# A change to a kernel

A Trainium2 kernel in raw Bass. Each change is traced through the code before it is run; then its result is given, and at the end why.

## The inputs

From the reference program:

~~~python
D_MODEL = 1024
BATCH = 1
SEQ = 256
DEPTH = 2
A_HEADS = 4
A_KEY_DIM = 128
A_VAL_DIM = 128
A_KEY_WIDTH = A_HEADS * A_KEY_DIM
A_WIDTH = A_HEADS * A_VAL_DIM
HGRN_CHUNK = 64
B_WIDTH = D_MODEL - A_WIDTH
B_BLOCKS = 8
B_BLOCK_DIM = B_WIDTH // B_BLOCKS
B_CONV = 4
RG_C = 8.0
C_HEADS = 16
C_HEAD_DIM = D_MODEL // C_HEADS
Q_BLOCK = 128
D_FF = 2816
FFN_CONV = 3
EPS = 1e-6
N_EVEN = (DEPTH + 1) // 2
N_ODD = DEPTH // 2
EVEN_SIZES = (A_KEY_WIDTH, A_KEY_WIDTH, A_WIDTH, A_WIDTH, B_WIDTH, B_WIDTH)
EVEN_IN = sum(EVEN_SIZES)
ODD_SIZES = (D_MODEL, D_MODEL, D_MODEL, C_HEADS)
ODD_IN = sum(ODD_SIZES)
CTX_LEN = 256
GRID_W = 64
NORM_EPS = 1e-6
HY_WIDTH = 1024
HY_SHORT = 3
HY_EMB = 33
HY_BANDS = (HY_EMB - 1) // 2
HY_HIDDEN = 64
HY_TARGET = 1e-2
HY_SHORT_DECAY_PCT = 0.3
HY_LONG_DECAY_PCT = 1.5
ATT_HEADS = 8
ATT_KV_HEADS = 2
HEAD_DIM = 128
ATT_WIDTH = ATT_HEADS * HEAD_DIM
ROPE_THETA = 10000.0
EVEN_MIX = HY_WIDTH + ATT_WIDTH
EVEN_IN_2 = sum(EVEN_SPLITS)
ML_V = 256
def setup_inputs(seed=0):
    out = dict(first_inputs(seed))
    for name, value in second_inputs(seed + 1).items():
        if name != "x":
            out[name + "_2"] = value
    return out
def setup_inputs(seed=0):
    import zlib
    import numpy as np
    out = dict(_drawn_inputs(seed))
    spreads = {}
    factors = {'hgrn_lb_logits': 8.0,
     'rg_ba': 8.0,
     'rg_bx': 8.0,
     'ffn_conv_b': 4.518,
     'b_mod_2': 2.692,
     'g_pre_2': 5.813,
     'g_post_2': 7.382,
     'e_conv_b_2': 8.0,
     'e_filt_freq_2': 8.0,
     'e_q_norm_2': 8.0,
     'e_k_norm_2': 8.0,
     'o_conv_b_2': 200.0,
     'o_head_norm_2': 139.481}
    for name, (base, spread) in spreads.items():
        noise = np.random.default_rng([zlib.crc32(name.encode()), seed]).standard_normal(out[name].shape)
        drawn = base * np.exp(spread * noise) if base else spread * noise
        out[name] = jnp.asarray(drawn.astype(out[name].dtype))
    for name, factor in factors.items():
        out[name] = (out[name] * factor).astype(out[name].dtype)
    return out
~~~

## The kernel

This version passes the check below. Parts that the changes do not touch are left out, as marked.

~~~python
from contextlib import ExitStack
import itertools
import math
import numpy as np
import concourse.bass as bass
from concourse import mybir
F32 = mybir.dt.float32
F32R = mybir.dt.float32r
ALU = mybir.AluOpType
ACT = mybir.ActivationFunctionType
AXX = mybir.AxisListType.X
EPS = 1e-6
# ... lines 13 to 25 left out
    at, out = 0, {}
# ... lines 27 to 30 left out
def const_layout():
    sizes = [("ident", 128), ("ones", 256), ("cols", 8), ("perm", 128), ("cos", 256), ("sin", 256), ("trif", 128),
             ("trib", 128), ("dft", 1024), ("idft", 1024)]
    at, out = 0, {}
# ... lines 35 to 38 left out
class Signal:
    def __init__(self, sem):
        self.sem, self.n, self.value = sem, 0, {}
    def done(self, *name):
        self.n += 1
        self.mark(*name)
        return self.sem, 1
# ... lines 46 to 48 left out
    def at(self, *name):
        return self.sem, self.value.get(name, 0)
    def last(self):
        return self.sem, self.n
class Engine:
    def __init__(self, e, signal):
        self.e, self.mine, self.waited = e, signal, {}
        self.done, self.mark, self.last = signal.done, signal.mark, signal.last
    def wait_ge(self, sem, value):
        if value > self.waited.get(sem.name, 0):
            self.waited[sem.name] = value
            self.e.wait_ge(sem, value)
class Counting:
    def then_inc(self, sem, n):
        return self
# ... lines 64 to 68 left out
class Ring:
    def __init__(self, tiles):
        self.tiles, self.n, self.holder, self.place, self.freed, self.held = tiles, 0, {}, {}, {}, set()
    def take(self, eng, *name):
        while self.n % len(self.tiles) in self.held:
            self.n += 1
        i = self.n % len(self.tiles)
        self.n += 1
        if i in self.holder:
            for sem, value in self.freed.get(self.holder[i], {}).values():
                eng.wait_ge(sem, value)
        self.holder[i] = name
        self.place[name] = i
        return self.tiles[i]
# ... lines 83 to 88 left out
    def of(self, *name):
        return self.tiles[self.place.get(name, 0)]
    def free(self, eng, *name):
        self.freed.setdefault(name, {})[eng.mine.sem.name] = eng.last()
class Stream:
    def __init__(self):
        self.plan, self.split, self.first, self.last = [], [], {}, {}
    def start(self):
        self.plan = []
    def tile(self, split, name, k, m, n=1):
        t = len(self.plan)
        c, o = t // TPC, t % TPC
        if c == len(self.split):
            self.split.append(split)
# ... lines 103 to 108 left out
        self.last[label] = (len(self.plan) - 1) // TPC
    def opens(self, *label):
        return self.first.get(label, 0)
    def chunk(self, *label):
        return self.last.get(label, 0)
def rounds(phases):
    out, live = [], []
    for i, n in enumerate(list(phases) + [0] * max(phases)):
        live.insert(0, [i, 0, n])
        for u in live:
            if u[1] < u[2]:
                out.append((u[0], u[1]))
# ... lines 121 to 134 left out
class Kernel:
    def __init__(self, nc, ctx, dram):
        def sb(name, *shape, dt=F32):
            return ctx.enter_context(nc.sbuf_tensor(name, [128, *shape], dt))
        def sem(name):
            return ctx.enter_context(nc.semaphore(name))
# ... lines 141 to 146 left out
        self.SM, self.MODB, self.AR = sb("SM", 320), sb("MODB", 208), sb("AR", NA)
        self.NS = sb("NS", 80)
        self.PSUM = [ctx.enter_context(nc.psum_tensor(f"PS{i}", [128, 512], F32)) for i in range(8)]
        self.PE, self.ACT = Signal(sem("pe_done")), Signal(sem("act_done"))
        self.DVE, self.POOL = Signal(sem("dve_done")), Signal(sem("pool_done"))
        self.s_w = [sem(f"weights_in{i}") for i in range(RAW)]
        self.s_cs, self.s_cs2, self.s_pr, self.s_gain = sem("consts_in"), sem("tables_in"), sem("params_in"), sem("gain_in")
        self.s_ng = sem("norm_gains_in")
# ... lines 155 to 160 stand in the diff
        self.ident, self.ones = self.C("ident"), self.C("ones")[:, 0:128]
        a = self.COFF["cols"][0]
        self.c_eps, self.c_even, self.c_odd, self.c_m0 = (self.CS[:, a + i:a + i + 1] for i in range(4))
        self.c_sum4 = self.CS[:, a + 4:a + 8]
        self.MODC, self.MC, self.SCC = self.MODB[:, 0:96], self.MODB[:, 96:160], self.MODB[:, 160:208]
        self.ws, self.side = Stream(), Stream()
        tmp = [t[:, :] for t in self.T]
        self.ps = Ring([b[:, :] for b in self.PSUM])
# ... lines 169 to 182 left out
    def ring(self, name, tiles):
        if name not in self.own:
            self.own[name] = Ring(tiles)
            self.rings.append(self.own[name])
# ... lines 187 to 196 left out
    def C(self, name, rows=128):
        a, n = self.COFF[name]
        return self.CS[0:rows, a:a + n]
# ... lines 200 to 202 left out
    def view(self, off, *shape):
        assert off + int(np.prod(shape)) <= NA, (off, shape)
        return shaped(self.AR, off, *shape)
# ... lines 206 to 238 left out
def pools_chunk(k):
    return k.ws.opens("odd2", "gate", 0)
# ... lines 241 to 262 left out
        for sem, value in ready(i):
# ... lines 264 to 276 left out
        for sem, value in ready(i):
# ... lines 278 to 291 left out
STAGES = ["even", "ffn0", "fox", "ffn1", "even2", "odd2"]
# ... lines 293 to 308 left out
def summed(k, s, kind, tb):
    by_dve = kind == "p" and (tb == 3 if s == "odd2" else s in SEAM_BANKS and tb < 2)
# ... lines 311 to 349 left out
def diagonal_dve(k, dve, s, tb, dg):
    dve.wait_ge(k.s_cs, 16)
    dve.wait_ge(*k.DVE.at(s, "p", tb, "r"))
    dve.e.tensor_scalar(dg, k.ident, stat(k, s, "p", tb)[3], None, ALU.mult).then_inc(*dve.done(s, "diag", "p", tb))
def turn_pe(k, pe, s, q, i, n, dg, take=True):
    b = k.ps.take(pe, s, "turned", q, i) if take else k.ps.of(s, "turned", q, i)
    pe.wait_ge(*k.DVE.at(s, "diag", "p", 2 * q + n))
# ... lines 357 to 360 left out
def high_act(k, act, s, q, j, hi, gain, shift=None):
# ... lines 362 to 369 left out
    else:
        act.wait_ge(*k.DVE.at(s, "shifted", q, j))
        act.e.activation(hi, k.whole(s, q).of(s, q, j), ACT.Copy).then_inc(*act.done(s, "hh", q, j))
# ... lines 373 to 418 left out
class Seam:
    def __init__(self, s, t, gain, shift=None, diag=None, hh=None, q=0):
        self.s, self.t, self.gain, self.shift, self.diag, self.hh, self.q = s, t, gain, shift, diag, hh, q
    def opens(self, k):
        return k.ws.opens(self.t, *{"even": ("f", 0), "fox": ("fc",), "even2": ("x1", 0), "odd2": ("gate", 0)}.get(
            self.t, ("up", 0)))
# ... lines 425 to 428 left out
def seam_act(k, act, m):
# ... lines 430 to 436 left out
    if m.s:
# ... lines 438 to 446 left out
        if m.t:
            cast_to(k, act, m.opens(k))
# ... lines 449 to 455 left out
    if m.t:
        cast_to(k, act, m.opens(k) + (not m.shift))
        for n, j in enumerate(TURNS):
# ... lines 459 to 462 left out
            if n == 3:
                cast_to(k, act, m.opens(k) + 1)
def seam_dve(k, dve, m, gain=0, rows=None):
    first, second = 2 * m.q, 2 * m.q + 1
    def gained(tb, h):
        dve.wait_ge(*k.ACT.at(m.s, "o", tb, "ss", h))
        gained_dve(k, dve, m.s, tb, h, k.ps.of(m.s, "out", tb, h), rows[h] if rows else k.T[4 + h][:, :])
        k.ps.free(dve, m.s, "out", tb, h)
    if m.s:
# ... lines 472 to 484 left out
        if m.t:
            root_dve(k, dve, m.t, "p", first)
            diagonal_dve(k, dve, m.t, first, m.diag[0])
# ... lines 488 to 493 left out
    elif m.t:
        mean_dve(k, dve, m.t, "p", first)
        root_dve(k, dve, m.t, "p", first)
        diagonal_dve(k, dve, m.t, first, m.diag[0])
    if m.t:
        mean_dve(k, dve, m.t, "p", second)
        root_dve(k, dve, m.t, "p", second)
        diagonal_dve(k, dve, m.t, second, m.diag[1])
        rest_to(k, dve, m.opens(k))
        for n, j in enumerate(TURNS):
# ... lines 504 to 509 left out
            if n == (3 if m.shift else 7):
                rest_to(k, dve, m.opens(k) + 1)
# ... lines 512 to 516 left out
def seam_pe(k, pe, m):
    banks = SEAM_BANKS.get(m.t, ()) if m.s else ()
    chunks = [4 * g + i for b in banks for g in MOD_BANKS[b] for i in range(4)]
    for n in range(2):
        for u in chunks[6:] if n else chunks[:6]:
            mod_pe(k, pe, u)
        for i in range(4):
            turn_pe(k, pe, m.t, m.q, i, n, m.diag[n], n == 0)
# ... lines 525 to 527 left out
def out_pe(k, pe, s, name, ks, kt, lhs, ready, tile=lambda i: i):
# ... lines 529 to 533 left out
    for i in ks:
# ... lines 535 to 544 left out
        else:
            late.append(i)
# ... lines 547 to 623 left out
def mod_turn_pe(k, pe, bank):
    pe.wait_ge(k.s_cs, 16)
    pe.wait_ge(*k.DVE.at("modrow", bank))
    rows, b = k.modrow[bank > 4], k.ps.of("mod", bank)
    for p in range(len(MOD_BANKS[bank])):
        for f in range(2):
            c = 256 * p + 4 * f
            mm = pe.e.matmul(b[:, c:c + 4], rows.of(bank)[:, 256 * p + 128 * f:256 * p + 128 * f + 128], k.c_sum4, start=True,
                             stop=True)
    mm.then_inc(*pe.done("modt", bank))
    rows.free(pe, bank)
# ... lines 635 to 664 left out
def gate_rows_pe(k, pe, l, q):
    pe.wait_ge(*k.DVE.at("gates", l))
    for h in range(2):
        b = k.ps.take(pe, "gaterow", l, q, h)
        for j in range(4):
            c = 32 * l + 16 + 2 * (4 * h + j) + q
            mm = pe.e.matmul(b[:, 128 * j:128 * j + 128], k.MC[:, c:c + 1].to_broadcast([128, 128]), k.ident, start=True,
                             stop=True)
        mm.then_inc(*pe.done("gaterow", l, q, h))
def gate_rows_act(k, act, l, q, dst):
    for h in range(2):
        act.wait_ge(*k.PE.at("gaterow", l, q, h))
        act.e.activation(dst[:, half(h)], k.ps.of("gaterow", l, q, h), ACT.Copy).then_inc(*act.done("gaterow", l, q))
# ... lines 678 to 681 left out
def seams(k):
    hh, hh2 = k.rview(8192, 8, 256), k.rview(0, 8, 512)
    def diag(*at):
# ... lines 685 to 691 left out
    return {"even": Seam(None, "even", gain(0), None, diag(4096, 5120), hh),
            "ffn0": Seam("even", "ffn0", gain(16), None, diag(8192, 9216), hh),
            "fox": Seam("ffn0", "fox", gain(32), None, diag(11392, 12416), hh),
            "ffn1": Seam("fox", "ffn1", gain(48), None, diag(8448, 9472), hh),
            "even2": Seam("ffn1", "even2", gain2(0, 0), shift(0, 0), diag(11392, 12416), hh2),
            "ctx": Seam(None, "even2", gain2(0, 1), shift(0, 1), diag(11392, 12416), hh2, 1),
            "odd2": [Seam("even2", "odd2", gain2(1, q), shift(1, q), diag(*((8192, 9216), (4096, 5120))[q]), hh2, q) for q in range(2)],
            "end": Seam("odd2", None, None)}
def gains_sp(k, sp, n):
    if n:
        sp.wait_ge(*k.DVE.at(("even", "ffn0", "fox")[n - 1], "x", 1, 1))
    else:
        sp.wait_ge(*k.DVE.at("even", "gated", 3))
    for h in range(2):
        sp.e.dma_start(k.T[4 + h][:, :], k.gains[n, :, half(h)]).then_inc(k.s_gain, 16)
# ... lines 707 to 711 left out
    b, act_ = k.ps.of(s, "ss")[:, 0:256], act.e.activation
    r, q = k.rb.take(act, s, "r")[:, 0:256], k.vv.take(act, s, "v")[:, 0:256]
    act.wait_ge(*k.PE.at(s, "ss"))
    act_(r, b, ACT.Ln, bias=k.c_eps, scale=1.0 / 128).then_inc(*act.done())
    act.wait_ge(*act.last())
    act_(r, r, ACT.Exp, scale=-0.5).then_inc(*act.done())
# ... lines 718 to 729 left out
        view = k.view
# ... lines 731 to 738 left out
        self.R, self.I = (k.X[:, 2 + i, :].rearrange("p (j t) -> p j t", j=4) for i in range(2))
# ... lines 740 to 748 left out
def even_pe(k, pe):
    L, s = Even(k), "even"
# ... lines 751 to 756 left out
    def head(h, p):
        if p == 0:
# ... lines 759 to 767 left out
            for i in range(2):
                t = pe.e.transpose(kt[:, 128 * i:128 * i + 128], L.E3[:, h, 128 * i:128 * i + 128], k.ident)
# ... lines 770 to 796 left out
    for kind in "fxq":
# ... lines 798 to 806 left out
    for kind in "gy":
# ... lines 808 to 812 left out
    for kind, n, p in EVEN_STEPS:
# ... lines 814 to 818 left out
def even_act(k, act):
    L, s, act_ = Even(k), "even", act.e.activation
    act.e.preload_act_table_set(LNEXP)
    seam_act(k, act, seams(k)[s])
    cast_to(k, act, k.ws.opens(s, "f", 0) + 2)
# ... lines 824 to 826 left out
    act_(L.sa, L.sa, ACT.Exp, scale=-1.0).then_inc(*act.done(s, "lam"))
# ... lines 828 to 834 left out
    def scores(h):
        act.wait_ge(*k.PE.at(s, "score", h))
        act.wait_ge(*k.DVE.at(s, "zero"))
        for i in range(2):
            for u in range(2):
                r = slice(64 * u, 64 * u + 64)
                act_(L.SC[r, h, i, r], k.ps.of(s, "score", h)[r, 128 * i + 64 * u:128 * i + 64 * u + 64], ACT.Copy).then_inc(
# ... lines 842 to 878 left out
    v0 = k.ws.opens(s, "v", 0)
# ... lines 880 to 888 left out
    def high(j):
        act.wait_ge(*k.DVE.at(s, "rgout", j))
        act_(L.Y[0][:, 4 + j, :], L.I[:, j, :], ACT.Copy).then_inc(*act.done(s, "yh", 4 + j))
    high(0)
    for n in range(2):
        act.wait_ge(*k.PE.at(s, "v", n))
        act_(L.V[:, n, :], k.ps.of(s, "v", n), ACT.Copy).then_inc(*act.done(s, "v", n))
# ... lines 896 to 899 left out
    for kind, h, p in EVEN_STEPS:
# ... lines 901 to 904 left out
        elif kind == "h" and p == 2:
            act.wait_ge(*k.PE.at(s, "o", h))
            act_(L.OH[h], k.ps.of(s, "o", h)[:, 0:256], ACT.Copy).then_inc(*act.done(s, "o", h))
# ... lines 908 to 913 left out
        elif kind == "h" and p == 4:
            act.wait_ge(*k.DVE.at(s, "gated", h))
            act_(L.Y[0][:, h, :], L.OH[h], ACT.Copy).then_inc(*act.done(s, "yh", h))
# ... lines 917 to 940 left out
def even_dve(k, dve):
    L, s, v = Even(k), "even", dve.e
# ... lines 943 to 945 left out
    rest_to(k, dve, k.ws.opens(s, "f", 0) + 2)
# ... lines 947 to 1023 left out
    v0 = k.ws.opens(s, "v", 0)
# ... lines 1025 to 1058 left out
    for kind, h, p in EVEN_STEPS:
# ... lines 1060 to 1092 left out
    L, s = Even(k), "even"
# ... lines 1094 to 1129 left out
def ffn_pe(k, pe, l):
    L = Ffn(k, l)
# ... lines 1132 to 1139 left out
    for j in range(22):
# ... lines 1141 to 1158 left out
        if ffn_ctx(l, j) is not None and ffn_ctx(l, j) >= 0:
            m = seams(k)["ctx"]
            for n in range(2):
                turn_pe(k, pe, m.t, 1, ffn_ctx(l, j), n, m.diag[n], n == 0)
# ... lines 1163 to 1165 left out
def ffn_act(k, act, l):
    L, act_ = Ffn(k, l), act.e.activation
# ... lines 1168 to 1171 left out
    for j, p in FFN_STEPS:
# ... lines 1173 to 1196 left out
        else:
            hi, lo = L.hid.take(act, s, j)
            act.wait_ge(*k.POOL.at(s, "gated", j))
            act_(hi, L.GV.of(s, j), ACT.Copy).then_inc(*act.done(s, "yh", j))
# ... lines 1201 to 1215 left out
def ctx_dve(k, dve):
# ... lines 1217 to 1219 left out
    for n in range(2):
        root_dve(k, dve, m.t, "p", 2 + n)
        diagonal_dve(k, dve, m.t, 2 + n, m.diag[n])
# ... lines 1223 to 1234 left out
    L, v = Ffn(k, l), dve.e
# ... lines 1236 to 1279 left out
    L = Ffn(k, l)
# ... lines 1281 to 1297 left out
        view = k.view
# ... lines 1299 to 1314 left out
def sums_sp(k, sp, j):
    L, s = Fox(k), "fox"
    sp.wait_ge(*k.DVE.at(s, "sums"))
    sp.wait_ge(*k.POOL.at(s, "ones"))
    sp.wait_ge(*k.PE.at(s, "S", 2 * j - 3, 1))
    for n, (r, rk, rq) in enumerate(HEAD_ROWS):
        Q, K = L.QK[j % 2][n]
        g = 2 * j + n
        sp.e.dma_start(K[rk:rk + 1, :], L.Lb[g:g + 1, :]).then_inc(k.s_sums[j % 2], 16)
        sp.e.dma_start(Q[rq:rq + 1, :], L.Lb[g:g + 1, :]).then_inc(k.s_sums[j % 2], 16)
def fox_pe(k, pe):
    L, s = Fox(k), "fox"
# ... lines 1327 to 1336 left out
    for h, p in FOX_STEPS:
# ... lines 1338 to 1353 left out
        elif p == 2:
            for i in range(2):
                b = k.ps.take(pe, s, "T", h, i)
                pe.wait_ge(*k.DVE.at(s, "p", h, i))
                for n in range(i + 1):
                    c = slice(128 * n, 128 * n + 128)
                    t = pe.e.transpose(b[:, c], L.PP.of(s, "p", h, i)[:, c], k.ident)
                t.then_inc(*pe.done(s, "T", h, i))
                L.PP.free(pe, s, "p", h, i)
        elif p == 3 and par:
# ... lines 1364 to 1369 left out
            for n, cols, keys in ((0, slice(0, 256), slice(0, 256)), (1, slice(128, 256), slice(256, 384))):
                for g in (h - 1, h):
                    r = slice(64 * (g % 2), 64 * (g % 2) + 64)
                    mm = pe.e.matmul(b[r, cols], L.V[:, n, 64 * g:64 * g + 64], L.PT[g % 4][:, keys], start=n == 0,
# ... lines 1374 to 1376 left out
def fox_act(k, act):
    L, s, act_ = Fox(k), "fox", act.e.activation
# ... lines 1379 to 1385 left out
    act_(L.La, L.La, ACT.Exp, scale=-1.0).then_inc(*act.done(s, "gate"))
    for c in range(2):
        cast_to(k, act, k.ws.chunk(s, "v", c, 0) + 2)
        for n in range(2):
            act.wait_ge(*k.PE.at(s, "v", c, n))
            act_(L.V[:, n, 512 * c:512 * c + 512], k.ps.of(s, "v", c, n), ACT.Copy).then_inc(*act.done(s, "v", c, n))
            k.ps.free(act, s, "v", c, n)
    for h, p in FOX_STEPS:
# ... lines 1394 to 1398 left out
        elif p == 0:
# ... lines 1400 to 1403 left out
            for n, (r, rk, rq) in enumerate(HEAD_ROWS):
                act_(L.QK[j % 2][n][1][r], k.ps.of(s, "kp", j)[r, 0:256], ACT.Copy).then_inc(*act.done(s, "k", j))
            k.ps.free(act, s, "kp", j)
        elif p == 1:
            for qb in range(2):
                end = 128 * (qb + 1)
                nm, su, rs = stats(k, 2 * h + qb)
                x = L.PP.of(s, "p", h, qb)
                act.wait_ge(*k.DVE.at(s, "max", h, qb))
                act_(x[:, 0:end], x[:, 0:end], ACT.Exp, bias=nm, scale=-1.0, accum_out=su).then_inc(
                    *act.done(s, "exp", h, qb))
        elif p == 2:
            pt = L.PT[h % 4]
            for i in range(2):
# ... lines 1418 to 1420 left out
                act_(pt[:, end - 128:2 * end - 128], k.ps.of(s, "T", h, i)[:, 0:end], ACT.Copy).then_inc(
                    *act.done(s, "T", h, i))
                k.ps.free(act, s, "T", h, i)
        elif p == 3 and par:
            act.wait_ge(*k.DVE.at(s, "y", j))
            act_(L.Y[0][:, j, :], L.YS[j % 3], ACT.Copy).then_inc(*act.done(s, "yh", j))
# ... lines 1427 to 1429 left out
def fox_dve(k, dve):
    L, s, v = Fox(k), "fox", dve.e
# ... lines 1432 to 1443 left out
    for c in range(2):
        mod_turn_dve(k, dve, SEAM_BANKS[s][c])
        c0 = k.ws.opens(s, "v", c, 0)
# ... lines 1447 to 1450 left out
    for h, p in FOX_STEPS:
# ... lines 1452 to 1465 left out
        elif p == 1:
            for qb in range(2):
                end = 128 * (qb + 1)
                nm, su, rs = stats(k, 2 * h + qb)
                x = L.PP.take(dve, s, "p", h, qb)[:, 0:end]
                dve.wait_ge(*k.PE.at(s, "S", h, qb))
                v.tensor_tensor_reduce(x, k.ps.of(s, "S", h, qb)[:, 0:end], L.MASK[:, 256 - end:256], 1.0, 3e38, ALU.add,
                                       ALU.min, nm).then_inc(*dve.done(s, "max", h, qb))
                k.ps.free(dve, s, "S", h, qb)
            for qb in range(2):
                nm, su, rs = stats(k, 2 * h + qb)
# ... lines 1477 to 1491 left out
    L, s = Fox(k), "fox"
# ... lines 1493 to 1511 left out
        view, tmp = k.view, [t[:, :] for t in k.T]
# ... lines 1513 to 1524 left out
        self.last = k.ws.chunk("even2", "cv", 7)
# ... lines 1526 to 1548 left out
        kind, i, p = steps[n]
# ... lines 1550 to 1562 left out
    L, L2 = Ffn(k, 1), Even2(k)
# ... lines 1564 to 1575 left out
    L, s = Even2(k), "even2"
# ... lines 1577 to 1586 left out
        pe.e.matmul(b, k.ones, L.mags(c, 0)[0], start=True, stop=True).then_inc(*pe.done(s, "norm", c))
# ... lines 1588 to 1597 left out
def filter_act(k, act, c, p):
    L, s = Even2(k), "even2"
# ... lines 1600 to 1603 left out
    if p == 2:
        act.wait_ge(*k.PE.at(s, "norm", c))
        act.wait_ge(*k.DVE.at(s, "hf", c - 1, 3))
        act.e.activation(L.NI, k.ps.of(s, "norm", c), ACT.Copy).then_inc(*act.done(s, "norm", c))
# ... lines 1608 to 1611 left out
    L, s, v = Even2(k), "even2", dve.e
# ... lines 1613 to 1640 left out
    L, s = Even2(k), "even2"
# ... lines 1642 to 1657 left out
        now, last, nxt, prv = d[:, :, 1:256], x[:, :, 0:255], d[:, :, 0:255], x[:, :, 1:256]
    else:
        now, last, nxt, prv = dst[:, 1:256], b[:, 0:255], dst[:, 0:255], b[:, 1:256]
# ... lines 1661 to 1668 left out
    act.e.activation(x, k.ps.of(s, kind, j), ACT.Tanh, scale=0.5).then_inc(*act.done(s, kind, j))
# ... lines 1670 to 1678 left out
def split_act(k, act, s, kind, j, hi, src, ready):
    act.wait_ge(*ready)
    act.e.activation(hi, src, ACT.Copy).then_inc(*act.done(s, kind, j, "yh"))
# ... lines 1682 to 1684 left out
def turn_unit_pe(k, pe, L, u):
    q, c = SPEC_UNITS[u]
    for tb in range(2):
        b = k.ps.take(pe, "even2", "gt", u, tb)
        c0 = 256 * q + 128 * tb
        for jj in range(4):
            pe.wait_ge(*k.DVE.at("even2", "g", 4 * c + jj))
            t = pe.e.transpose(b[:, 128 * jj:128 * jj + 128], L.G[:, 4 * c + jj, c0:c0 + 128], k.ident)
        t.then_inc(*pe.done("even2", "gt", u, tb))
def turn_unit_act(k, act, L, u):
# ... lines 1695 to 1698 left out
    for tb in range(2):
        act.wait_ge(*k.PE.at("even2", "gt", u, tb))
        act.e.activation(L.turned(k, u)[0][:, tb, :], k.ps.of("even2", "gt", u, tb), ACT.Copy).then_inc(
# ... lines 1702 to 1709 left out
def even2_pe(k, pe):
    L, s = Even2(k), "even2"
# ... lines 1712 to 1723 left out
    for u, p in SPEC_STEPS:
# ... lines 1725 to 1737 left out
        else:
            rows = [L.SPC.of(s, q, c, 0, 0), L.SPC.of(s, q, c, 1, 0), L.SPC.of(s, q, c, 0, 1), L.C1.of(s, q, c, 1, 1)]
            pe.wait_ge(*k.DVE.at(s, "spec", q, c))
            for jj in range(4):
                b = k.ps.take(pe, s, "y", q, 4 * c + jj)
                for f in range(4):
                    mm = pe.e.matmul(b[:, 0:256], rows[f][:, 128 * jj:128 * jj + 128], L.idft(f), start=f == 0, stop=f == 3)
# ... lines 1745 to 1749 left out
    for kind, i, p in ATT_STEPS:
        if kind in "kq" and p == 0:
# ... lines 1752 to 1771 left out
        elif kind in "kq":
# ... lines 1773 to 1789 left out
        elif p == 1:
            h, q = i // 2, i % 2
            nk = 4 if q == 0 else 2
            for qb in range(2):
                b = k.ps.take(pe, s, "T", i, qb)
                pe.wait_ge(*k.DVE.at(s, "p", i, qb))
                for n in range(nk):
                    c = slice(128 * n, 128 * n + 128)
                    t = pe.e.transpose(b[:, c], k.at2.of(s, "p", i, qb)[:, c], k.ident)
# ... lines 1799 to 1833 left out
def last_tokens_pe(k, pe, label, name, kt, m, lhs, order, ready):
# ... lines 1835 to 1843 left out
    for n in order:
        for i in range(2, kt):
            if n == order[0]:
                w.append(weights(k, pe, True, name, i, m, 4))
# ... lines 1848 to 1861 left out
def even2_act(k, act):
    L, s, act_ = Even2(k), "even2", act.e.activation
    for j in range(8):
# ... lines 1865 to 1868 left out
        if j == 7:
            act.wait_ge(*k.PE.at("weights", before(k, L.last + 1)))
            act_(L.place(k, L.last + 1)[0], k.C("dft"), ACT.Copy).then_inc(*act.done(s, "table"))
# ... lines 1872 to 1880 left out
    for kind, i, p in ATT_STEPS:
# ... lines 1882 to 1894 left out
        elif kind == "k" and p == 0:
# ... lines 1896 to 1899 left out
            act_(dst, k.ps.of(s, kind, i), ACT.Copy).then_inc(*act.done(s, kind, i))
# ... lines 1901 to 1905 left out
        elif kind == "v":
            cast_to(k, act, k.ws.chunk(s, "v", 0) + 2)
            for n in range(4):
                act.wait_ge(*k.PE.at(s, "v", n))
                act_(L.VT[:, n, :], k.ps.of(s, "v", n)[:, 0:256], ACT.Copy).then_inc(*act.done(s, "v", n))
# ... lines 1911 to 1917 left out
        elif kind == "a" and p == 0:
            nk = 4 if i % 2 == 0 else 2
            for qb in range(2):
                nm, su, rs = stats(k, 2 * i + qb)
# ... lines 1922 to 1924 left out
                act_(x[:, 0:128 * nk], k.ps.of(s, "S", i, qb)[:, 0:128 * nk], ACT.Exp, bias=nm,
                     scale=query_columns(k, i // 2)[2][:, n:n + 1], accum_out=su).then_inc(*act.done(s, "exp", i, qb))
                k.ps.free(act, s, "S", i, qb)
        elif kind == "a" and p == 3 and i % 2:
            h, q = i // 2, i % 2
            act.wait_ge(*k.PE.at(s, "o", i))
            act_(L.Q[:, h, 256 * q:256 * q + 256], k.ps.of(s, "o", i)[:, 0:256], ACT.Copy).then_inc(*act.done(s, "o", i))
            k.ps.free(act, s, "o", i)
        elif kind == "a" and p == 1:
# ... lines 1934 to 1936 left out
            act_(L.PT[(2 * i + 1) % 6][:, 0:128 * nk], k.ps.of(s, "T", i, 1)[:, 0:128 * nk],
                 ACT.Copy).then_inc(*act.done(s, "T", i, 1))
# ... lines 1939 to 1941 left out
    for h in range(2):
        tokens_ahead(k, act, (s, "half", h), cast_to)
        for n in range(4):
            act.wait_ge(*k.PE.at(s, "half", h, n))
            act_(L.MIX[:, n, half(h)], k.ps.of(s, "half", h, n), ACT.Copy).then_inc(*act.done(s, "half", h, n))
# ... lines 1947 to 1959 left out
    lat, ctx = seams(k)["odd2"]
# ... lines 1961 to 1963 left out
    def taken_in(tb, h):
        x_ready(k, act, s, tb, h)
        squares_act(k, act, "odd2", "p", tb, h, k.X[:, tb, half(h)])
# ... lines 1967 to 1976 left out
    root_act(k, act, "odd2", "p", 2)
    taken_in(3, 0)
    root_act(k, act, "odd2", "p", 3)
    cast_to(k, act, ctx.opens(k))
    mixed(0, 1)
    for i, j in enumerate(TURNS):
        high(ctx, j)
        if i == 1:
            cast_to(k, act, ctx.opens(k) + 1)
# ... lines 1986 to 1989 left out
        elif i == 4:
            cast_to(k, act, ctx.opens(k) + 2)
    for tb in (0, 1):
        taken_in(tb, 0)
        taken_in(tb, 1)
        root_act(k, act, "odd2", "p", tb)
    for j in TURNS:
        high_shifted_act(k, act, "odd2", 0, j, lat.high(j), lat.gain(j), lat.shift(j))
    cast_to(k, act, k.ws.opens("odd2", "v", 0, 0))
def tokens_ahead(k, eng, label, split):
    for c in range(k.ws.opens(*label, 0), k.ws.chunk(*label, 0) + 1):
        split(k, eng, c + 2)
def even2_dve(k, dve):
    L, s, v = Even2(k), "even2", dve.e
# ... lines 2004 to 2054 left out
    for kind, i, p in ATT_STEPS:
        if kind in "kq":
            dst = (L.KR if kind == "k" else L.Q)[:, i, :]
        if kind in "kq" and p == 0:
# ... lines 2059 to 2113 left out
        elif p == 0:
            nk = 4 if i % 2 == 0 else 2
            for qb in range(2):
                nm, su, rs = stats(k, 2 * i + qb)
                dve.wait_ge(*k.PE.at(s, "S", i, qb))
                v.tensor_reduce(nm, k.ps.of(s, "S", i, qb)[:, 0:128 * nk], AXX, ALU.max, negate=True).then_inc(*dve.done())
# ... lines 2120 to 2122 left out
                v.tensor_tensor(nm, nm, query_columns(k, i // 2)[2][:, n:n + 1], ALU.mult).then_inc(
                    *dve.done(s, "max", i, qb))
            for qb in range(2):
                nm, su, rs = stats(k, 2 * i + qb)
# ... lines 2127 to 2183 left out
    lat, ctx = seams(k)["odd2"]
    def turned_by(tb):
        root_dve(k, dve, "odd2", "p", tb)
        diagonal_dve(k, dve, "odd2", tb, (lat, ctx)[tb // 2].diag[tb % 2])
# ... lines 2188 to 2196 left out
    mean_dve(k, dve, "odd2", "p", 2)
# ... lines 2198 to 2201 left out
    squares_dve(k, dve, "odd2", 3)
    turned_by(2)
    mean_dve(k, dve, "odd2", "p", 3)
# ... lines 2205 to 2207 left out
    for i, j in enumerate(TURNS):
        whole_dve(k, dve, "odd2", 1, j, ctx.gain(j), ctx.shift(j))
# ... lines 2210 to 2212 left out
        elif i == 3:
            rest_to(k, dve, ctx.opens(k) + 1)
        elif i == 5:
            rest_to(k, dve, ctx.opens(k) + 2)
# ... lines 2217 to 2220 left out
    for tb in (0, 1):
        mean_dve(k, dve, "odd2", "p", tb)
        turned_by(tb)
    for j in TURNS:
        low_shifted_dve(k, dve, "odd2", 0, j, lat.low(j), lat.gain(j))
    rest_to(k, dve, k.ws.opens("odd2", "v", 0, 0))
    mod_row_dve(k, dve, 7)
def even2_pool(k, pool):
    L, s = Even2(k), "even2"
    for kind, i, p in ATT_STEPS:
# ... lines 2231 to 2234 left out
    lat, ctx = seams(k)["odd2"]
# ... lines 2236 to 2245 left out
    for i, j in enumerate(TURNS):
        low_of_whole(k, pool, "odd2", 1, j, ctx.high(j), ctx.low(j))
# ... lines 2248 to 2251 left out
class Odd2:
    def __init__(self, k):
        view, SM = k.view, k.SM
        self.VTall = view(0, 16, 257)
        self.VT = [view(2056 * i, 4, 514) for i in range(2)]
        self.NM = view(4112, 2, 256)
        self.LI, self.LF, self.LB, self.LM = (view(5136 + 1024 * i, 2, 512) for i in range(4))
        self.AN, self.GI, self.GF = view(9232, 2, 512), view(10256, 512), view(10768, 512)
        self.EM = view(10256, 2, 256)
        self.a1, self.a2, self.AC = view(11280, 512), view(11792, 512), SM[:, 256:320]
# ... lines 2262 to 2268 stand in the diff
        self.junk = k.ring("o2junk", [k.T[4][:, 256 * i:256 * i + 256] for i in range(2)])
        self.EMC = SM[:, 0:32]
        self.HH, self.Y = k.rview(0, 8, 512), k.rview(8192, 16, 256)
    def value(self, h, n):
        return self.VT[h // 2 % 2][:, n, 257 * (h % 2):257 * (h % 2) + 257]
# ... lines 2274 to 2279 stand in the diff
def norm_columns(k, j):
    return [k.SM[:, 160 + 32 * (j % 2) + 4 * i:164 + 32 * (j % 2) + 4 * i] for i in range(5)]
ODD2_STEPS = [(h, p) for r in range(12) for h, p in ((r - 3, 4), (r - 3, 3), (r - 3, 6), (r - 2, 2), (r - 4, 5), (r - 1, 1),
                                                        (r, 0)) if 0 <= h < 8 and (p < 5 or h % 2) and (h, p) != (7, 5)]
ODD2_STEPS.remove((2, 0))
ODD2_STEPS.insert(ODD2_STEPS.index((1, 0)) + 1, (2, 0))
R8 = slice(0, 8)
# ... lines 2287 to 2293 left out
def early_pe(k, pe, s, name, hl, ready):
    for kind, h, m in EARLY:
# ... lines 2296 to 2298 left out
    for n, i in enumerate(TURNS):
        for kind, h, m in EARLY:
            w, end = weights(k, pe, True, name, i, m)
            k.late[kind, h].append((w, end))
# ... lines 2303 to 2305 left out
    for kind, h, m in EARLY:
# ... lines 2307 to 2309 left out
        for sem, value in ready(i):
            pe.wait_ge(sem, value)
        for kind, h, m in EARLY:
# ... lines 2313 to 2320 left out
def odd2_pe(k, pe):
    L, s = Odd2(k), "odd2"
# ... lines 2323 to 2344 left out
    def columns_of_rows():
        b = k.ps.take(pe, s, "cols")
        pe.wait_ge(*k.DVE.at(s, "em", 1))
        for d in range(2):
            for n in range(4):
                c = 8 * (4 * d + n)
                pe.e.transpose(b[:, c:c + 8], L.AN[R8, d, 128 * n:128 * n + 128], k.ident[R8, R8])
            for qb in range(2):
# ... lines 2353 to 2363 stand in the diff
        pe.wait_ge(*k.POOL.at(s, "wc", h, d))
        for qb in range(2):
            b = k.ps.take(pe, s, "num", h, d, qb)[:, 0:257]
            blocks_seen = seen(d, qb)
            for n in blocks_seen:
                mm = pe.e.matmul(b, L.WW[d][:, n, 128 * qb:128 * qb + 128], L.value(h, n), start=n == 2,
                                 stop=n == blocks_seen[-1])
            mm.then_inc(*pe.done(s, "num", h, d, qb))
    def feats(j):
        for n in range(2):
            b = k.ps.take(pe, s, "feats", j, n)
            for qb in range(2):
                pe.wait_ge(*k.DVE.at(s, "gated", j, n, qb))
                for vb in range(2):
                    c = 256 * n + 128 * vb
                    t = pe.e.transpose(b[:, 256 * vb + 128 * qb:256 * vb + 128 * qb + 128],
                                       L.HS[j % 2][:, qb, c:c + 128], k.ident)
            t.then_inc(*pe.done(s, "feats", j, n))
    for h, p in ODD2_STEPS:
# ... lines 2383 to 2388 left out
            if h == 0:
                columns_of_rows()
        elif p == 1:
            qh, kh = L.QK[h % 2]
            for i in range(2):
                b = k.ps.take(pe, s, "st", h, i)
                pe.wait_ge(*k.DVE.at(s, "silu", h))
                for n in (2 * i, 2 * i + 1):
# ... lines 2397 to 2406 stand in the diff
            kind = "oz"[h % 2]
            project_tokens(k, pe, (s, kind, j), "o_w_in", 8, {"o": 32, "z": 48}[kind] + 4 * j, blocks(L.HH), 2, 512, ready)
        elif p == 6 and j < 2:
            project_tokens(k, pe, (s, "v", j + 2), "o_w_in", 8, 16 + 4 * (j + 2), blocks(L.HH), 4, 512, ready)
        elif p == 5:
            feats(j)
    def back(*ks):
        out_pe(k, pe, s, "o_w_out", ks, 16, blocks(L.Y), lambda i: (k.ACT.at(s, "yh", i), k.DVE.at(s, "yl", i)))
# ... lines 2415 to 2419 left out
def odd2_act(k, act):
    L, s, act_ = Odd2(k), "odd2", act.e.activation
# ... lines 2422 to 2427 left out
    act_(L.a1, L.a1, ACT.Exp, scale=-1.0).then_inc(*act.done(s, "gate"))
    cast_to(k, act, k.ws.opens(s, "v", 0, 0) + 1)
    act.wait_ge(*k.DVE.at(s, "ones"))
    def values(p, ns=range(4)):
        for n in ns:
            act.wait_ge(*k.PE.at(s, "v", p, n))
            act.wait_ge(*k.PE.at(s, "num", 2 * p - 3, 1, 1))
            act_(L.VT[p % 2][:, n, :].rearrange("p (h v) -> p h v", h=2)[:, :, 0:256], halves(k.ps.of(s, "v", p, n)),
                 ACT.Copy).then_inc(*act.done(s, "v", p, n))
            k.ps.free(act, s, "v", p, n)
    def silu(kind, h, dst):
# ... lines 2439 to 2441 left out
        if h < 2:
            act.wait_ge(*k.DVE.at(s, "em", 1))
# ... lines 2444 to 2448 left out
        act_(x, dst, ACT.Tanh, scale=0.5).then_inc(*act.done(s, kind, h, "tanh"))
    cast_to(k, act, k.ws.chunk(s, "v", 0, 0) + 2)
    values(0)
    cast_to(k, act, k.ws.chunk(s, "v", 1, 0))
    for kind, h in AHEAD:
        silu(kind, h, L.QK[h][kind == "k"])
    values(1, (0, 1))
    cast_to(k, act, k.ws.chunk(s, "v", 1, 0) + 1)
# ... lines 2457 to 2468 stand in the diff
        for n in range(2):
            dg = slice(128 * n, 128 * n + 128)
            if n == d:
                oc = slice(128, 256) if n == 0 else slice(0, 128)
                act_(W[:, n, oc], nm[:, oc], ACT.Exp, bias=col[n]).then_inc(*act.done())
            act.wait_ge(*k.DVE.at(s, "diag", h, d, n))
            act_(W[:, n, dg], W[:, n, dg], ACT.Exp).then_inc(*act.done(s, "wl", h, d))
        for n in (2, 3):
            act_(W[:, n, :], nm, ACT.Exp, bias=col[n]).then_inc(*act.done(s, "wc", h, d))
# ... lines 2478 to 2484 left out
    for h, p in ODD2_STEPS:
        j, n = divmod(h, 2)
        if p == 0:
# ... lines 2488 to 2490 left out
            if h == 0:
                act.wait_ge(*k.PE.at(s, "cols"))
                act.wait_ge(*k.DVE.at(s, "cols"))
                act_(L.EMC, k.ps.of(s, "cols")[:, 64:96], ACT.Exp).then_inc(*act.done(s, "floor"))
                k.ps.free(act, s, "cols")
        elif p == 1:
            if h == 1:
                cast_to(k, act, k.ws.opens(s, "o", 0, 0) + 2)
            if h == 0:
                cast_to(k, act, k.ws.chunk(s, "q", 1) + 2)
            for i in range(2):
                act.wait_ge(*k.PE.at(s, "st", h, i))
                act.wait_ge(*k.DVE.at(s, "w", h - 2, 1))
                act.wait_ge(*k.POOL.at(s, "wc", h - 2, 1))
                act_(L.ST[h % 2][:, 2 * i:2 * i + 2, :], halves(k.ps.of(s, "st", h, i)), ACT.Copy,
# ... lines 2506 to 2557 left out
def odd2_dve(k, dve):
    L, s, v = Odd2(k), "odd2", dve.e
    v.memset(L.VTall[:, :, 256:257], 1.0).then_inc(*dve.done(s, "ones"))
    def gates():
# ... lines 2562 to 2567 left out
        for d in range(2):
            for dst, src, row in ((L.LI, L.GI, 64 * d), (L.LF, L.GF, 64 * d + 32)):
                for o, c in ((0, cx), (256, lat)):
                    x = src[row:row + 8, c]
                    v.tensor_copy(dst[R8, d, o:o + 256], x[:, ::-1] if d else x).then_inc(*dve.done())
            yield
        one8 = k.C("ones", 8)
        for d in range(2):
            dve.wait_ge(*dve.last())
            v.tensor_tensor_scan(L.LB[R8, d, 0:256], one8, L.LF[R8, d, 0:256], 0.0, ALU.mult, ALU.add).then_inc(*dve.done())
            dve.wait_ge(*dve.last())
            v.tensor_tensor_scan(L.LB[R8, d, 256:512], one8, L.LF[R8, d, 256:512], L.LB[R8, d, 255:256], ALU.mult,
# ... lines 2580 to 2582 left out
            v.tensor_tensor(L.LI[R8, d, :], L.LI[R8, d, :], L.LB[R8, d, :], ALU.subtract).then_inc(*dve.done())
            dve.wait_ge(*dve.last())
            v.tensor_tensor_scan(L.LM[R8, d, :], L.LI[R8, d, :], L.LI[R8, d, :], 0.0, ALU.max, ALU.max).then_inc(*dve.done())
            yield
            dve.wait_ge(*dve.last())
            v.tensor_tensor(L.LB[R8, d, :], L.LB[R8, d, :], L.LM[R8, d, :], ALU.add).then_inc(*dve.done())
# ... lines 2589 to 2591 left out
            v.tensor_copy(L.AN[R8, d, 0:256], way(L.LI[R8, d, 256:512])).then_inc(*dve.done())
            v.tensor_copy(L.AN[R8, d, 256:512], way(L.LI[R8, d, 0:256])).then_inc(*dve.done())
            v.tensor_scalar(L.NM[R8, d, :], way(L.LM[R8, d, 256:512]), -1.0, None, ALU.mult).then_inc(*dve.done())
            v.tensor_scalar(L.EM[R8, d, :], way(L.LB[R8, d, 256:512]), -1.0, None, ALU.mult).then_inc(*dve.done(s, "em", d))
# ... lines 2596 to 2606 left out
    slow, c0 = gates(), k.ws.opens(s, "v", 0, 0)
    for n, steps in enumerate(GATE_STEPS):
        rest_to(k, dve, c0 + n + 2)
        if n == 4:
            mod_turn_dve(k, dve, 7)
        for _ in range(steps):
            next(slow, None)
    whole(slow)
    dve.wait_ge(*dve.last())
    for kind, h in AHEAD:
# ... lines 2617 to 2624 stand in the diff
            v.scalar_tensor_tensor(W[:, n, dg], nm[:, dg], L.AC[:, c:c + 1], k.C("trib" if d else "trif"), ALU.add,
                                   ALU.add).then_inc(*dve.done(s, "diag", h, d, n))
        dve.wait_ge(*k.ACT.at(s, "wl", h, d))
        for n in range(2):
            c = spans(d)[n]
            v.tensor_tensor(W[:, n, c], W[:, n, c], L.ST[h % 2][:, n, c], ALU.mult).then_inc(*dve.done(s, "w", h, d))
    def sums(h, d):
        dve.wait_ge(*k.ACT.at(s, "floor"))
# ... lines 2633 to 2650 left out
    for h, p in ODD2_STEPS:
        j, n = divmod(h, 2)
        hs = L.HS[j % 2]
        if p == 0:
# ... lines 2655 to 2657 left out
            if h == 0:
                dve.wait_ge(*k.PE.at(s, "cols"))
                v.tensor_copy(L.AC, k.ps.of(s, "cols")[:, 0:64]).then_inc(*dve.done(s, "cols"))
                k.ps.free(dve, s, "cols")
        elif p == 1:
            if h == 1:
                rest_to(k, dve, k.ws.opens(s, "o", 0, 0) + 2)
# ... lines 2665 to 2731 left out
def odd2_pool(k, pool):
    L, s = Odd2(k), "odd2"
    for h, p in ODD2_STEPS:
        if p in (1, 2):
            W = L.WW[p - 1]
            pool.wait_ge(*k.ACT.at(s, "wc", h, p - 1))
            pool.e.tensor_tensor(W[:, 2:4, :], W[:, 2:4, :], L.ST[h % 2][:, 2:4, :], ALU.mult).then_inc(
                *pool.done(s, "wc", h, p - 1))
# ... lines 2740 to 2772 left out
def side_loads(k):
    out, s = {}, "even"
    o = k.ws.opens(s, "out", 0)
    def ask(c, g, n, *waits):
        out.setdefault(c, []).append((g, n, waits))
# ... lines 2778 to 2781 left out
    ask(o + 7, 1, 3, low)
    for n in range(3):
        ask(o + 7, 2, n, low)
    ask(o + 8, 2, 3, k.PE.at(s, "o", 3))
    for g, n in itertools.product((4, 5), range(4)):
        ask(k.ws.opens("ffn0", "up", 0) + 10 + 5 * (4 * (g - 4) + n), g, n, k.PE.at("modgroup", 2))
    for n in range(4):
# ... lines 2789 to 2794 stand in the diff
    gains = {k.ws.chunk("even", "out") + 3: 0}
    for n, first in enumerate((("ffn0", "up", 0), ("fox", "fc"), ("ffn1", "up", 0))):
        gains[k.ws.opens(*first) + 6] = n + 1
# ... lines 2798 to 2803 stand in the diff
            for sem, value in waits:
                sp.wait_ge(sem, value)
            e.dma_start(k.beside_stream(g)[n], k.wsrc[len(k.ws.split) + 4 * list(SIDE).index(g) + n]).then_inc(k.s_side[g], 16)
        if c == 0:
            for i in range(2):
                e.dma_start(k.X[:, i, :], k.x[i]).then_inc(k.s_x[i], 16)
            e.dma_start(k.CS[:, 0:n1], k.cs[:, 0:n1]).then_inc(k.s_cs, 16)
            e.dma_start(k.PR[:, 0:64], k.pr[:, 0:64]).then_inc(k.s_ng, 16)
        if c == 1:
            e.dma_start(k.PR[:, 64:], k.pr[:, 64:]).then_inc(k.s_pr, 16)
        if c == 9:
            e.dma_start(k.CS[:, n1:], k.cs[:, n1:]).then_inc(k.s_cs2, 16)
        if c == context:
            sp.wait_ge(*k.PE.at("modgroup", 7))
            for i in range(2):
                e.dma_start(k.X[:, 2 + i, :], k.ctx[i]).then_inc(k.s_x[2 + i], 16)
        if c in gains:
# ... lines 2821 to 2826 stand in the diff
            if k.ws.split[c - RAW]:
                sp.wait_ge(*rest_done(k, c - RAW))
            else:
                sp.wait_ge(*k.PE.at("weights", c - RAW))
        e.dma_start(k.RAWB[:, c % RAW, :], k.wsrc[c]).then_inc(k.s_w[c % RAW], 16)
    for tb in range(2):
        for h in range(2):
            x_ready(k, sp, "odd2", tb, h)
# ... lines 2835 to 2862 left out
def constants():
# ... lines 2864 to 2869 left out
    put("ident", np.eye(128))
# ... lines 2871 to 2884 left out
    cols = np.zeros((128, 8))
    cols[:, 0] = EPS
    cols[0:64, 1] = 0.125
    cols[64:, 2] = 0.125
    cols[1:, 3] = 1
    for s in range(2):
        for half in range(2):
            cols[32 * half + s::64, 4 + 2 * half + s] = 1
    put("cols", cols)
# ... lines 2894 to 2958 left out
    ws = np.zeros((nchunk, 128, TPC, 128), np.float32)
    for t, (name, k, m) in enumerate(plan):
        ws[t // TPC, :, t % TPC, :] = mats[name][128 * k:128 * k + 128, 128 * m:128 * m + 128]
    ws = ws.reshape(nchunk, 128, TPC * 128)
# ... lines 2963 to 2978 left out
def kernel(**inputs):
# ... lines 2980 to 2982 left out
    args = [nc.dram_tensor(k, v, F32, kind="ExternalInput").ap() for k, v in SHAPES.items()]
    out = nc.dram_tensor("out", (2, 128, 1024), F32, kind="ExternalOutput").ap()
# ... lines 2985 to 2987 left out
~~~

## The check

Each version is built for the chip and then run in the instruction-level simulator with its race detector on. The run must end, and the outputs must be finite and agree with the reference within bounds. A version can fail by a data race, a semaphore race, a deadlock, NaN or inf, wrong values, a read of memory that it has not written, or a refusal by the build. The simulator fills memory that was never written with NaN and refuses most reads of bytes that still belong to an earlier tile.

## Change 1, to the kernel above

~~~diff
--- before.py
+++ after.py
@@ -155,6 +155,9 @@
         self.s_x = [sem(f"x_in{i}") for i in range(4)]
         self.s_rg, self.s_fw, self.s_fw2 = sem("rg_in"), sem("filter_in"), sem("filter3_in")
         self.s_sums = [sem(f"gate_sums_in{i}") for i in range(2)]
+        self.stab = nc.dram_tensor("stabilizers", (8, 2, 256), F32, kind="Internal").ap()
+        self.s_stab = sem("stabilizers_out")
+        self.s_rows = [sem(f"stabilizer_rows_in{d}") for d in range(2)]
         self.s_dec, self.s_out = sem("decay_in"), sem("out_written")
         self.s_side = {g: sem(f"mod_group{g}_in") for g in SIDE}
         self.POFF, self.COFF = param_layout()[0], const_layout()[0]
@@ -2262,7 +2265,7 @@
         self.QK = [(view(5136 + 768 * i, 256), view(5392 + 768 * i, 512)) for i in range(2)]
         self.ST = [view(6672 + 1024 * i, 4, 256) for i in range(2)]
         self.WW = [view(8720 + 1024 * i, 4, 256) for i in range(2)]
-        self.NMS = [view(10768 + 256 * i, 256) for i in range(2)]
+        self.NMS = [[view(a + 256 * i, 256) for i in range(2)] for a in (10768, 4624)]
         self.HS = [view(11280 + 1024 * i, 2, 512) for i in range(2)]
         self.GP = view(0, 1024)
         self.gate = k.ring("o2gate", [t[:, :] for t in k.RB])
@@ -2274,6 +2277,18 @@
 def floor_column(L, h, d, qb):
     c = 8 * (2 * d + qb) + h
     return L.EMC[:, c:c + 1]
+def row_in(k, h, d):
+    return k.s_rows[d], 16 * (h + 1)
+def row_sp(k, sp, h, d):
+    L, s = Odd2(k), "odd2"
+    if (h, d) == (0, 0):
+        sp.wait_ge(*k.DVE.at(s, "em", 1))
+        sp.e.dma_start(k.stab, L.NM[R8, :, :]).then_inc(k.s_stab, 16)
+        sp.wait_ge(k.s_stab, 16)
+        sp.wait_ge(*k.PE.at(s, "cols"))
+    sp.wait_ge(*k.ACT.at(s, "wc", h - 2, d))
+    sp.wait_ge(*k.DVE.at(s, "diag", h - 2, d, 1))
+    sp.e.dma_start(L.NMS[h % 2][d], k.stab[h, d:d + 1, :].partition_broadcast(128)).then_inc(k.s_rows[d], 16)
 def den_column(k, h, d, qb):
     c = 128 + 4 * (h % 2) + 2 * d + qb
     return k.SM[:, c:c + 1]
@@ -2353,11 +2368,6 @@
                 c = 64 + 8 * (2 * d + qb)
                 t = pe.e.transpose(b[:, c:c + 8], L.EM[R8, d, 128 * qb:128 * qb + 128], k.ident[R8, R8])
         t.then_inc(*pe.done(s, "cols"))
-    def rows(h, d):
-        b = k.ps.take(pe, s, "rows", h, d)
-        pe.wait_ge(*k.DVE.at(s, "em", 1))
-        pe.e.matmul(b[:, 0:256], k.ident[R8, h:h + 1].to_broadcast([8, 128]), L.NM[R8, d, :], start=True,
-                    stop=True).then_inc(*pe.done(s, "rows", h, d))
     def outs(h, d):
         pe.wait_ge(*k.ACT.at(s, "v", h // 2, 3))
         pe.wait_ge(*k.DVE.at(s, "w", h, d))
@@ -2397,10 +2407,8 @@
                     mm = pe.e.matmul(b[:, 256 * (n % 2):256 * (n % 2) + 256], kh[:, 128 * n:128 * n + 128], qh, start=True,
                                      stop=True)
                 mm.then_inc(*pe.done(s, "st", h, i))
-            rows(h, 0)
         elif p == 2:
             outs(h, 0)
-            rows(h, 1)
         elif p == 3:
             outs(h, 1)
         elif p == 4:
@@ -2457,12 +2465,8 @@
     values(1, (2, 3))
     cast_to(k, act, k.ws.chunk(s, "v", 1, 0) + 2)
     def weights_of(h, d):
-        W, nm = L.WW[d], L.NMS[d]
-        act.wait_ge(*k.PE.at(s, "rows", h, d))
-        act.wait_ge(*k.PE.at(s, "cols"))
-        act_(nm, k.ps.of(s, "rows", h, d)[:, 0:256], ACT.Copy).then_inc(*act.done(s, "rows", h, d))
-        k.ps.free(act, s, "rows", h, d)
-        act.wait_ge(*act.last())
+        W, nm = L.WW[d], L.NMS[h % 2][d]
+        act.wait_ge(*row_in(k, h, d))
         act.wait_ge(*k.PE.at(s, "num", h - 1, d, 1))
         act.wait_ge(*k.DVE.at(s, "cols"))
         col = [L.AC[:, 8 * (4 * d + n) + h:8 * (4 * d + n) + h + 1] for n in range(4)]
@@ -2617,8 +2621,8 @@
         silu(kind, h, L.QK[h][kind == "k"])
     rest_to(k, dve, k.ws.chunk(s, "v", 1, 0) + 2)
     def weights_of(h, d):
-        W, nm = L.WW[d], L.NMS[d]
-        dve.wait_ge(*k.ACT.at(s, "rows", h, d))
+        W, nm = L.WW[d], L.NMS[h % 2][d]
+        dve.wait_ge(*row_in(k, h, d))
         dve.wait_ge(*k.PE.at(s, "num", h - 1, d, 1))
         for n in range(2):
             dg, c = slice(128 * n, 128 * n + 128), 8 * (4 * d + n) + h
@@ -2789,6 +2793,15 @@
         ask(k.ws.opens("fox", "fc") + 8 + 4 * n, 7, n, k.PE.at("modgroup", 5))
         ask(k.ws.chunk("ffn1", "up", 36) + 8 + 3 * n, 9, n, k.PE.at("modgroup", 7), k.DVE.at("even2", "sides", 1, 1))
     return out
+def row_loads(k):
+    out, s = {}, "odd2"
+    for h in range(8):
+        for d in range(2):
+            c = k.ws.opens(s, "q", h + d) + 5 if 1 < h + d < 8 else k.ws.opens(s, "z", 2, 0) + 5
+            if h < 2:
+                c = k.ws.chunk(s, "k", 2) + 4
+            out.setdefault(c, []).append((h, d))
+    return out
 def sp_program(k, e):
     sp = Engine(e, Signal(k.s_out))
     n1 = k.COFF["cols"][0] + 8
@@ -2798,6 +2811,7 @@
     sums = {k.ws.chunk("fox", "v", 1, 0) + 5: (0, 1)}
     for j in range(2, 8):
         sums[k.ws.chunk("fox", "kp", j - 1) + 7] = (j,)
+    rows = row_loads(k)
     side, context = side_loads(k), k.ws.opens("ffn1", "up", 0) + 8
     for c in range(len(k.ws.split)):
         for g, n, waits in side.get(c, ()):
@@ -2821,6 +2835,8 @@
             gains_sp(k, sp, gains[c])
         for j in sums.get(c, ()):
             sums_sp(k, sp, j)
+        for h, d in rows.get(c, ()):
+            row_sp(k, sp, h, d)
         if c == 6:
             e.dma_start(Even(k).RGW, k.rgw).then_inc(k.s_rg, 16)
         if c >= RAW:
~~~

### Trace

1. Hunks in order.
 - `Kernel.__init__`: a DRAM tensor `stab` (8, 2, 256), a semaphore `s_stab`, and two semaphores `s_rows[d]`, one per direction.
 - `Odd2.NMS`: from two 256-column buffers at 10768 to a 2 by 2 set, at 10768, 11024, 4624 and 4880, indexed `[h % 2][d]`.
 - New `row_in` and `row_sp`: a DMA of `NM` to DRAM, then one broadcast DMA per (h, d) into `NMS`.
 - `odd2_pe`: `rows` and its two calls go, and with them the PSUM takes named "rows".
 - `odd2_act.weights_of`: the copy from PSUM and its waits go; `row_in` replaces them.
 - `odd2_dve.weights_of`: the wait on ACT "rows" becomes `row_in`.
 - `row_loads` and `sp_program`: the row DMAs are placed at chunk indices of the weight stream.

2. Space of the new buffers. `VT` covers 0 to 4112, since 2056 + 4·514 = 4112. `NM` covers 4112 to 4624. `LI` begins at 5136. The new pair covers 4624 to 4880 and 4880 to 5136, so it fits exactly between `NM` and `LI`. The later `QK` views also begin at 5136. The other pair, 10768 to 11280, lies over `GF`, ends where `HS` and `a1` begin, and starts where `WW[1]` ends (8720 + 2048 = 10768). No new overlap appears within the class.

3. Are the old contents dead when the first DMA writes? The first call runs `sp.wait_ge(*k.DVE.at(s, "em", 1))`. The DVE copies out of `GF` precede that operation, so 10768 to 11280 is free. Earlier tenants of 4624 to 5136 belong to previous stages or to this stage's own seam, ahead of the gates on DVE. Some of those stages' lines are left out, but nothing printed touches the gap so late. No fault appears here.

4. Who writes the DRAM rows? For each d, DVE writes `L.NM[R8, d, :]` just before `EM` under the mark ("em", d). The value for ("em", 1) therefore counts both `NM` writes. `sp.e.dma_start(k.stab, L.NM[R8, :, :])` moves 8 by 2 by 256 elements and has the semaphore `s_stab` to itself. `sp.wait_ge(k.s_stab, 16)` holds the issuing queue until the data has landed. The DRAM read of each row follows its write; this closes.

5. Do the removed waits leave a hole? ACT formerly waited for PE "cols" before writing `W`, because `WW` overlaps `AN` and `EM`. Now SP waits for `k.PE.at(s, "cols")` before issuing any row, and ACT waits for a row increment. Any row increment at all follows "cols", so the ordering carries over. DVE receives the same through its own `row_in`. The wait on PE "num" h−1 stays on both engines.

6. Is a buffer overwritten while it is still read? Row (2, 0) goes to `NMS[0][0]`, last read for h = 0 by ACT (through "wc") and by DVE (through "diag", n = 1). `row_sp` waits on `k.ACT.at(s, "wc", h - 2, d)` and `k.DVE.at(s, "diag", h - 2, d, 1)`. The same holds for h = 7 over h = 5. Reuse of the buffers is covered.

7. What orders the increments of `s_rows[d]`? `row_loads` gives h < 2 one common chunk, `c = k.ws.chunk(s, "k", 2) + 4`. The list at that chunk begins (0,0), (0,1), (1,0), (1,1). For (0,0) SP waits as above and issues a DMA with `.then_inc(k.s_rows[d], 16)`. For (1,0) the waits are ACT ("wc", −1, 0) and DVE ("diag", −1, 0, 1). Neither name exists, and `at` returns `self.value.get(name, 0)`, so both are waits for 0, which `Engine.wait_ge` does not even emit. Hence (1,0) is issued with nothing between it and the completion of (0,0).

8. Which increments can meet the wait for row (0,0)? `row_in(k, 0, 0)` is `k.s_rows[0], 16`. Two DMAs, each bringing 16, are in flight on that semaphore. The Trainium skill's page on DMA says that a DMA's semaphore is raised by up to 16 engines that finish independently, that completion is not FIFO per issuing engine, and that two DMAs in flight on one semaphore can satisfy a wait before the first has fully landed. For example, 10 increments from row (0,0) and 6 from row (1,0) make 16 while part of `NMS[0][0]` is still stale. Being on one SP queue does not rescue this, by the same page. The pair (0,1) and (1,1) on `s_rows[1]` has the same shape.

9. Does some other wait separate the two? Only the DMA of (0,1) lies between them, and it uses the other semaphore and waits on "wc" −2, which is again zero. ACT and DVE place no hold on SP between these two. The passing code contrasts: `s_w[c % RAW]` is separate per weight slot, and its `c - RAW` wait stands before reuse. The question stays open on the side of failure.

10. Does it recur? Row (2,0) needs ACT "wc" (0,0), which needs only a count of 16. Row (1,0) may still be missing, so the wait for 32 can mix rows 1 and 2. For the last trip, row (7,0) waits for "wc" (5,0), with row (6,0) possibly in flight against the wait for 112. Two heads per semaphore can thus overlap throughout.

11. Could SP block the stream? Row (0,0) waits for "cols" before chunk `c` is issued. PE reaches "cols" at step (0,0), ahead of head 2's k tiles, and the row stands four chunks past those. For h from 2 on, with h + d up to 7, the loads stand at `opens(s, "q", h + d) + 5`, and (7,1) stands at z 2. The prefetch depth `RAW` and the stream order are left out, so a cycle can be neither shown nor fully excluded.

12. Operand legality: SBUF to DRAM and DRAM to SBUF on SP are plain F32 copies, with no PSUM side. The destination is 128 by 256, the source one row repeated; a source may repeat by the skill's DMA page. How `partition_broadcast` treats the leading 1 is not printed.

13. Weighing: buffer reuse, DRAM order and the removed waits close. The shared count on `s_rows[d]` does not close, and it is present on every schedule from the first pair of rows. Its data consequence, a read of a row not yet landed, depends on timing and comes second. The forecast is a semaphore race at the wait for 16 on `s_rows[0]`.

Verdict before the run: it fails with a semaphore race (chance of passing: 15 in 100).

### Result

The version failed with a semaphore race.

~~~text
SemaphoreRace: DVE (I-15597) waits for semaphore $123 stabilizer_rows_in0 >= 16, which can be met by SP (I-17363) (incremented it to 16) and also by SP (I-17365) (incremented it to 32): on hardware the wait may pass after either.
~~~

## Trying a fix

Steps 7 and 8 found this fault: the DVE wait for `stabilizer_rows_in0 >= 16` can be met by I-17363 (to 16), likely row (0,0), or by I-17365 (to 32), likely row (1,0). A repair needs one semaphore per parity and direction, matching `NMS[h % 2][d]`; step 10's later pairs then separate too.

~~~diff
--- before.py
+++ after.py
@@ -158,5 +158,5 @@
         self.stab = nc.dram_tensor("stabilizers", (8, 2, 256), F32, kind="Internal").ap()
         self.s_stab = sem("stabilizers_out")
-        self.s_rows = [sem(f"stabilizer_rows_in{d}") for d in range(2)]
+        self.s_rows = [[sem(f"stabilizer_rows_in{i}_{d}") for d in range(2)] for i in range(2)]
         self.s_dec, self.s_out = sem("decay_in"), sem("out_written")
         self.s_side = {g: sem(f"mod_group{g}_in") for g in SIDE}
@@ -2279,5 +2279,5 @@
     return L.EMC[:, c:c + 1]
 def row_in(k, h, d):
-    return k.s_rows[d], 16 * (h + 1)
+    return k.s_rows[h % 2][d], 16 * (h // 2 + 1)
 def row_sp(k, sp, h, d):
     L, s = Odd2(k), "odd2"
@@ -2289,5 +2289,5 @@
     sp.wait_ge(*k.ACT.at(s, "wc", h - 2, d))
     sp.wait_ge(*k.DVE.at(s, "diag", h - 2, d, 1))
-    sp.e.dma_start(L.NMS[h % 2][d], k.stab[h, d:d + 1, :].partition_broadcast(128)).then_inc(k.s_rows[d], 16)
+    sp.e.dma_start(L.NMS[h % 2][d], k.stab[h, d:d + 1, :].partition_broadcast(128)).then_inc(k.s_rows[h % 2][d], 16)
 def den_column(k, h, d, qb):
     c = 128 + 4 * (h % 2) + 2 * d + qb
~~~

Rows h and h + 2 now share a semaphore, and SP issues the later one only after "wc" and "diag" of h, operations behind both engines' waits for row h. Every increment is thus ordered after the earlier waits. Each semaphore ends at 64. Two more semaphores are taken, against the 256 on the core, of which some are reserved. The main risk left is a hidden deadlock from SP's place in the weight stream, which the left-out lines do not settle; passing is still likely. Chance of passing: 80 in 100.

The patched version passed the check.

The run confirms that one semaphore per parity and direction removes the race and that no fault behind it shows in the simulator; the patched version was not run on a chip. The patch cures the fault: the next load on each semaphore comes behind both engines' waits. It adds no wait and gives up only two semaphores, no overlap and no part of the change. The deadlock named as the main risk did not appear.

## Why change 1 failed

The deciding rule is in the Trainium skill's DMA page: the 16 increments of a DMA come from engines that finish independently, so two DMAs in flight on one semaphore can fill a count early. Where DMAs share a semaphore, an increment that a wait did not count is safe only behind that wait or behind the counted increments. Before the change, PE made the rows and ACT copied them, and each wait counted marks of one in-order engine. A chip could read a partly stale `NMS` row (not run).

The trace in hindsight. The forecast was right, and steps 7 and 8 decided it. Step 10's extension agrees with the waits in `row_sp`: row (2,0) names only head 0's marks, so by those waits row (1,0) may be outstanding. The message does not reach that far, and the stream's own waits depend on left-out lines. Step 11 rested on left-out lines (`RAW`, the stream order); the patched version keeps the same placement and its run ended, which settles the block as to the simulator. Step 12's doubt about `partition_broadcast` is settled likewise, since that DMA differs only in its semaphore. Step 3 also leaned on left-out stages.

To carry over. When several DMAs count on one semaphore and a wait counts only the earlier ones, check that the next DMA on it is ordered after that wait or after the counted ones have completed, above all in the first trips, where reuse waits resolve to 0.
